# A change to a kernel

A Trainium2 kernel in Tile. Each change is traced through the code before it is run; then its result is given, and at the end why.

## The inputs

From the reference program:

~~~python
D_MODEL = 1024
BATCH = 1
SEQ = 1024
DEPTH = 2
N_MIXERS = 2
N_A_LAYERS = (DEPTH + 1) // 2
N_B_LAYERS = DEPTH // 2
RMS_EPS = 1e-6
LRU_WIDTH = D_MODEL
LRU_HEADS = 4
LRU_BLOCK = LRU_WIDTH // LRU_HEADS
CONV_WIDTH = 4
LRU_C = 8.0
RWKV_HEAD = 64
RWKV_HEADS = D_MODEL // RWKV_HEAD
DECAY_LORA = 64
AAA_LORA = 64
GATE_LORA = 128
RWKV_GN_EPS = 64e-5
MEM_LEN = 256
MEM_HEADS = 4
MEM_HEAD_DIM = D_MODEL // MEM_HEADS
D_FF = 4 * D_MODEL
kernel_name = "hybrid_rglru_rwkv7_memxattn"
~~~

The reference program's inputs, by name, type and shape:

~~~text
x: float32 [1, 1024, 1024]
mem: float32 [1, 256, 1024]
ln_gains: float32 [2, 6, 1024]
mem_norm: float32 [1024]
a_conv_w: float32 [1, 4, 1024]
a_conv_b: float32 [1, 1024]
a_w_in: float32 [1, 1024, 2048]
a_b_in: float32 [1, 2048]
a_gate_w: float32 [1, 2, 4, 256, 256]
a_gate_b: float32 [1, 2, 4, 256]
a_lambda: float32 [1, 1024]
a_w_out: float32 [1, 1024, 1024]
a_b_out: float32 [1, 1024]
b_mu: float32 [1, 6, 1024]
b_w_rkv: float32 [1, 3, 1024, 1024]
b_w0: float32 [1, 1024]
b_w1: float32 [1, 1024, 64]
b_w2: float32 [1, 64, 1024]
b_a0: float32 [1, 1024]
b_a1: float32 [1, 1024, 64]
b_a2: float32 [1, 64, 1024]
b_g1: float32 [1, 1024, 128]
b_g2: float32 [1, 128, 1024]
b_k_k: float32 [1, 1024]
b_k_a: float32 [1, 1024]
b_r_k: float32 [1, 16, 64]
b_gn_g: float32 [1, 1024]
b_gn_b: float32 [1, 1024]
b_w_o: float32 [1, 1024, 1024]
c_w_q: float32 [2, 1024, 1024]
c_w_kv: float32 [2, 1024, 2048]
c_w_o: float32 [2, 1024, 1024]
m_w_up: float32 [2, 1024, 4096]
m_w_down: float32 [2, 4096, 1024]
~~~

## The kernel

This version passes the check below. Parts that the changes do not touch are left out, as marked.

~~~python
from contextlib import ExitStack
import concourse.bass as bass
import concourse.tile as tile
from concourse import mybir
from concourse.masks import make_identity
F32 = mybir.dt.float32
F32R = mybir.dt.float32r
AF = mybir.ActivationFunctionType
ALU = mybir.AluOpType
AX = mybir.AxisListType
PSUM = bass.MemoryType.PSUM
DRAM = bass.MemoryType.DRAM
BUFS = {"u": 45}
LATE = 2
FETCH = (0, 2)
HALVES = 6
START = (1, 2, 2)
UP = (2, 2)
DOWN = (2, 2)
DSUMS = {"t1": ((0, 0), (0, 1), (0, 0)), "t2": ((0, 0), (1, 1), (0, 0)),
         "t3": ((0, 1), (1, 1), (0, 1)), "t4": ((1, 0), (1, 0), (0, 0))}
ROOM = {"w": 2}
D = 1024
KT = 8
EPS = 1e-6
class Nothing:
    def __getattr__(self, name):
        return self
    def __getitem__(self, key):
        return self
    def __call__(self, *a, **k):
        return self
    def __iter__(self):
        return iter([self, self])
class Net:
    def __init__(self, ctx, tc, I, plan=None):
        self.rec = plan is None
        self.plan = [] if self.rec else plan
        self.taken = self.loaded = self.split_done = 0
        self.raws, self.parts, self.rows = {}, {}, {}
        self.later, self.between = [], []
        self.depth, self.ahead = 2, 3
        self.I = I
        self.n = 0
        if self.rec:
            self.tc = self.nc = self.ctx = Nothing()
            ctx = tc = Nothing()
        else:
            self.tc, self.nc, self.ctx = tc, tc.nc, ctx
        self.cpool = ctx.enter_context(tc.tile_pool(name="cp", bufs=1))
        self.up = ctx.enter_context(tc.tile_pool(name="up", bufs=1))
        self.zp = ctx.enter_context(tc.tile_pool(name="zp", bufs=1))
        self.sp = ctx.enter_context(tc.tile_pool(name="sp", bufs=24))
        self.pstack = None
        self.psum_layout(4, 0)
        self.dp = ctx.enter_context(tc.tile_pool(name="dp", bufs=1, space=DRAM))
        nc = self.nc
        self.ident = self.const([128, 128], "ident")
        if not self.rec:
            make_identity(nc, self.ident)
        self.nhalf = self.const([128, 16], "nhalf")
        nc.gpsimd.memset(self.nhalf, -0.5)
        self.mem = [self.unit() for _ in range(2)]
        for i, t in enumerate(self.mem):
            nc.sync.dma_start(t, I["mem"][0, i * 128:i * 128 + 128, :])
        self.cols()
        self.cols_fill(nc.scalar, 128)
    def pin(self, ins):
        return self.tc.keep_in_program_order(ins)
    def nm(self, s):
        self.n += 1
        return f"{s}{self.n}"
    def const(self, shape, name):
        return self.cpool.tile(shape, F32, name=name, tag=name)
    def unit(self, dt=F32, tag="u"):
        return self.up.tile([128, 1024], dt, name=self.nm(tag), tag=tag, bufs=BUFS[tag])
    def half_big(self, shape, dt=F32):
        return self.zp.tile([128] + shape, dt, name=self.nm("z"), tag="z", bufs=2)
    def big(self, shape=(8, 512)):
        return [self.half_big(list(shape)) for _ in range(2)]
    def small(self, n=4):
        return self.sp.tile([128, 4], F32, name=self.nm("s"), tag="s")[:, :n]
    def psum_layout(self, two, one):
        if self.rec:
            self.pp = self.pq = Nothing()
            return
        if self.pstack is not None:
            self.pstack.close()
        self.pstack = self.ctx.enter_context(ExitStack())
        pool = lambda n, b: self.pstack.enter_context(self.tc.tile_pool(name=self.nm(n), bufs=b, space=PSUM))
        self.pp = pool("pp", two) if two else None
        self.pq = pool("pq", one) if one else None
    def psum(self):
        return self.pp.tile([128, 1024], F32, name=self.nm("p"), tag="p")
    def bank(self):
        return self.pq.tile([128, 512], F32, name=self.nm("q"), tag="q")
    def dram(self, shape, dt=F32):
        n = self.nm("d")
        return self.dp.tile(shape, dt, name=n, tag=n)
    def cols(self):
        nc, I = self.nc, self.I
        self.col_rows = rows = []
        self.coli = {}
        pos = 0
        self.colt = self.const([128, 328], "colt")
        def add(name, ap, n):
            nonlocal pos
            rows.append((ap.rearrange("a (k p) -> (a k) p", p=128), pos, n * 8))
            self.coli[name] = pos
            pos += n * 8
# ... lines 111 to 126 left out
    def cols_fill(self, queue, upto):
        nc = self.nc
        t = self.unit()
        start = self.col_rows[0][1]
        o = 0
        while self.col_rows and self.col_rows[0][1] + self.col_rows[0][2] <= upto:
            ap, pos, n = self.col_rows.pop(0)
            queue.dma_start(t[o:o + n, 0:128], ap)
            o += n
        p = self.part()
        nc.tensor.transpose(p[:, :o], t[:o, 0:128], self.ident[:o, :o])
        nc.vector.tensor_copy(self.colt[:, start:start + o], p[:, :o])
    def col(self, name, k):
        i = self.coli[name] + k
        return self.colt[:, i:i + 1]
    def colv(self, name, n=8):
        i = self.coli[name]
        return self.colt[:, i:i + n]
    def bcast(self, row):
        t = self.unit()
        self.nc.sync.dma_start(t, row.partition_broadcast(128))
        return t
    def split(self, src, h=None, l=None, view=None, eng=None):
        h = self.unit(F32R) if h is None else h
        l = self.unit(F32R) if l is None else l
        hv, lv = (h, l) if view is None else (view(h), view(l))
        self.nc.scalar.copy(hv, src)
        (eng or self.nc.vector).tensor_tensor(lv, src, hv, ALU.subtract)
        return h, l
    def load(self, desc):
# ... lines 157 to 193 left out
    def take(self, desc):
        if self.rec:
            self.plan.append(desc)
            return Nothing() if desc[0] in "dab" else (Nothing(), Nothing())
# ... lines 198 to 204 left out
        self.advance(i)
        return self.parts.pop(i)
    def within(self, i, j, room):
        return j < len(self.plan) and sum(ROOM.get(e[0], 1) for e in self.plan[i + 1:j + 1]) <= room
    def advance(self, i):
        while self.split_done < self.loaded and self.within(i, self.split_done, self.depth):
            j = self.split_done
            raw = self.raws.pop(j)
            kind = self.plan[j][0]
            if kind == "w":
# ... lines 215 to 224 left out
    def part(self):
        return self.bank() if self.pq is not None else self.psum()[:, 0:512]
    def halves(self):
        if self.pq is not None:
            return [self.bank() for _ in range(2)]
        p = self.psum()
        return [p[:, 0:512], p[:, 512:1024]]
    def wf(self, w, f):
        return self.take(("f", w[:, f * 128:f * 128 + 128]))
    def wk(self, rows):
        return self.take(("k", rows if isinstance(rows, list) else [rows]))
    def mm3(self, o, a, b, first, last, **kw):
        ah, al = a
        bh, bl = b
        mm = self.nc.tensor.matmul
        mm(o, ah, bh, start=first, stop=False, **kw)
        mm(o, ah, bl, start=False, stop=False, **kw)
        mm(o, al, bh, start=False, stop=last, **kw)
    def rstd(self, src, junk, n=D, eps=EPS, ss=None):
        nc = self.nc
        if ss is None:
            ss = self.small(1)
            nc.scalar.activation(junk, src, AF.Square, accum_out=ss)
        v = self.small(1)
        nc.gpsimd.tensor_scalar(v, ss, 1.0 / n, eps, ALU.mult, ALU.add)
        r = self.small(1)
        nc.gpsimd.tensor_tensor(r, v, self.nhalf[:, :1], ALU.pow)
        return r
    def prenorm_tile(self, x):
        o = self.unit()
        r = self.rstd(x, o)
        self.nc.vector.tensor_scalar(o, x, r, None, ALU.mult)
        return o
    def half(self, n=512, tiles=None):
        m = 1024 // n
        c = KT // m
        tiles = [self.unit(F32R) for _ in range(2 * c)] if tiles is None else tiles
        h, l = tiles[:c], tiles[c:]
        at = lambda t, k: t[k // m][:, (k % m) * n:(k % m) * n + n]
        return [(at(h, k), at(l, k)) for k in range(KT)]
    def transpose_in(self, xs, g, raw=None, dst=None):
# ... lines 266 to 268 left out
        for k in range(KT):
# ... lines 270 to 276 left out
            nc.scalar.activation(h, o, AF.Copy, scale=gc)
            if raw is not None:
                nc.scalar.activation(raw(k), o, AF.Copy, scale=gc)
            if raw is not None and k % 2:
                nc.gpsimd.tensor_tensor(l, raw(k), h, ALU.subtract)
            else:
                nc.vector.scalar_tensor_tensor(l, o, gc, h, ALU.mult, ALU.subtract)
        return dst
    def combine_in(self, xs, hf, g, B):
# ... lines 286 to 296 left out
        def parts(name, ts, big=False):
            if big:
                z = self.half_big([4, 1024], F32R)
                st = [z[:, i, :] for i in range(4)]
            else:
                st = [self.unit(F32R) for _ in range(4)]
            for i, t in enumerate(ts):
                self.split(t, st[i], st[2 + i])
            at = lambda o, k: st[o + k // 2][:, (k % 2) * 512:(k % 2) * 512 + 512]
            B[name] = [(at(0, k), at(2, k)) for k in range(4)]
        r = lambda h, j: [raw[h, 2 * j + i] for i in range(2)]
        if hf == 0:
            parts("b11", r(0, 0), True)
# ... lines 310 to 326 left out
    def combine_w(self, two, first):
# ... lines 328 to 330 left out
        s, t = self.unit(), self.unit()
        sub = lambda o, x, y: nc.gpsimd.tensor_tensor(o, x, y, ALU.subtract)
        nc.gpsimd.tensor_tensor(s[:, a], f1[:, a], f1[:, b], ALU.add)
        sub(s[:, b], s[:, a], f0[:, a])
# ... lines 335 to 344 left out
    def combine_d(self, name, g):
        f = self.rows[g]
        if name in DSUMS:
            o, x, y = DSUMS[name]
            for i in range(2):
                self.nc.gpsimd.tensor_tensor(f[o][i], f[x][i], f[y][i], ALU.subtract)
            return [self.split(f[o][0]), self.split(f[o][1], eng=self.nc.gpsimd)]
        return [self.split(t) for t in f[{"b11": (0, 0), "b21": (1, 0), "b22": (1, 1)}[name]]]
    def product(self, o, a, b, first, last):
        h, l = a
        for k in range(4):
            ks = slice(k * 128, k * 128 + 128)
            self.mm3(o, (h[:, ks], l[:, ks]), b[k], first and k == 0, last and k == 3, skip_group_check=True)
    def cphase(self, w, n, B, func, evac, ahead=2):
        nc = self.nc
        a, b = slice(0, 512), slice(512, 1024)
        st = {}
        def begin(i):
            two, first = self.take(("w", w, i))
            h, l = first
            x, z = self.part(), self.part()
            c0, c1 = self.unit(), self.unit()
            self.product(x, (h[:, a], l[:, a]), B["b11"], True, False)
            nc.scalar.copy(c0[:, a], x)
            self.product(z, (h[:, b], l[:, b]), B["b21"], True, True)
            nc.vector.tensor_add(c0[:, a], c0[:, a], z)
            st[i] = x, c0, c1, two, first
        def finish(i):
            x, c0, c1, two, first = st[i]
            st[i] = x, [], c0, c1, self.combine_w(two, first)
        def p6(x, y, c0, c1, A):
            self.product(x, A["s2"], B["t2"], False, False)
            nc.scalar.copy(c0[:, b], x)
        def p5(x, y, c0, c1, A):
            y.append(self.part())
            self.product(y[0], A["s1"], B["t1"], True, False)
            nc.scalar.copy(c1[:, b], y[0])
        def p7(x, y, c0, c1, A):
            self.product(x, A["s3"], B["t3"], False, False)
            nc.vector.tensor_add(c1[:, b], c1[:, b], x)
        def p3(x, y, c0, c1, A):
            self.product(y[0], A["s4"], B["b22"], False, True)
            nc.vector.tensor_add(c0[:, b], c0[:, b], y[0])
        def p4(x, y, c0, c1, A):
            self.product(x, A["a22"], B["t4"], False, True)
            nc.scalar.activation(c1[:, a], x, func)
        def end(i):
            c0, c1 = st.pop(i)[2:4]
            nc.scalar.activation(c0, c0, func)
            nc.scalar.activation(c1[:, b], c1[:, b], func)
            behind.append(evac(i, c0, c1))
        behind = []
        def rest():
            while behind:
                behind.pop(0)()
        def together(two, mid=lambda: None):
            for i in two:
                if i == n - 1:
                    self.depth, self.ahead = 0, 0
                begin(i)
                finish(i)
            mid()
            for step in (p5, p6, p7, p3, p4):
                for i in two:
                    step(*st[i])
            for i in two:
                end(i)
# ... lines 412 to 438 left out
    def tile_of(self, z):
        return lambda tt: z[tt // 4][:, :, (tt % 4) * 128:(tt % 4) * 128 + 128]
    def tphase(self, rows, z, post):
        zs = {}
        def zsplit(tt):
            if tt < 8:
                zs[tt] = self.split(z(tt), view=lambda t: t.rearrange("p (k t) -> p k t", t=128))
# ... lines 446 to 459 left out
    def catch_up(self):
        while self.later:
            self.later.pop(0)()
    def tail(self, grow, xsrc, xdst, nextg, raw=None, last=False, combine=False):
        nc = self.nc
        gb = self.bcast(grow)
# ... lines 466 to 468 left out
        def turn(xs, hf):
            if combine:
                return self.combine_in(xs, hf, nextg, xt)
            xt.append(self.transpose_in(xs, nextg, None if raw is None else (lambda k: raw[hf][:, k, :])))
        todo, held = {}, {}
        def fetch(tt):
            if tt < 8 and tt not in held:
                held[tt] = self.unit()
                nc.sync.dma_start(held[tt], xsrc[tt * 128:tt * 128 + 128, :])
# ... lines 478 to 498 left out
                def third():
                    nc.vector.tensor_scalar(o, x, rn, None, ALU.mult)
                    st["xs"].append(o)
                    if tt % 4 == 3:
                        self.later.append(lambda xs=st["xs"]: turn(xs, tt // 4))
                        st["xs"] = []
                todo[tt, 2] = third
            todo[tt, 1] = second
        def post(tt, src, ss=None):
            self.catch_up()
            first(tt, src, ss)
            for t, n in ((tt - 1, 1), (tt - 2, 2)) + (((tt, 1), (tt - 1, 2), (tt, 2)) if tt == 7 or mlp and tt == 3 else ()):
                if (t, n) in todo:
                    todo.pop((t, n))()
        return post, xt
    def head(self, x, g, raw=None, beside=(0, 0)):
        xt = []
        ts = [self.unit() for _ in range(8)]
        for i, t in enumerate(ts):
            self.nc.sync.dma_start(t, x[i * 128:i * 128 + 128, :])
        for hf in range(2):
            xs = [self.prenorm_tile(t) for t in ts[hf * 4:hf * 4 + 4]]
            self.memkv(0, beside[hf])
            xt.append(self.transpose_in(xs, g, None if raw is None else (lambda k: raw[hf][:, k, :])))
        return xt
    def lncol(self, layer, i):
        return self.coli["ln"] + (layer * 6 + i) * 8
# ... lines 526 to 540 left out
    def rglru(self, xt, post):
# ... lines 542 to 547 left out
        def u_head(hd):
            def evac(f, p):
                k = f - 8
                u = self.unit()
                nc.scalar.activation(u, p, AF.Identity, bias=self.col("b_in", f))
                c = self.unit()
                cw = lambda tap: self.col("conv_w", tap * 8 + k)
                nc.vector.tensor_scalar(c, u, cw(3), self.col("conv_b", k), ALU.mult, ALU.add)
                for s in (1, 2, 3):
                    nc.vector.scalar_tensor_tensor(c[:, s:], u[:, :1024 - s], cw(3 - s), c[:, s:], ALU.mult, ALU.add)
                conv[k] = (c, *self.split(c))
            self.fphase(w_in, [8 + 2 * hd, 9 + 2 * hd], xt, evac)
# ... lines 560 to 592 left out
        def y_tiles(fs):
            def evac(f, p):
                y = self.unit()
                nc.scalar.activation(y, p, AF.Gelu_apprx_tanh, bias=self.col("b_in", f))
                ys[f] = y
            self.fphase(w_in, fs, xt, evac)
        def mix(f):
            y, h = ys.pop(f), hs.pop(f)
            for hf in range(2):
                s = slice(hf * 512, hf * 512 + 512)
                nc.vector.tensor_mul(z[hf][:, f, :], y[:, s], h[:, s])
# ... lines 604 to 608 left out
        for f in range(4, 8):
            y_tiles([f])
            mix(f)
        bb = self.bcast(I["a_b_out"][0])
        def post_b(tt, p):
            t = self.unit()
            nc.vector.tensor_add(t, p, bb)
            post(tt, t)
        w = I["a_w_out"][0]
        self.tphase([w[k * 128:k * 128 + 128, :] for k in range(KT)], self.tile_of(z), post_b)
    def memory(self):
        nc, I = self.nc, self.I
        ts = self.mem
        self.mtd = self.dram([4, 128, 1024])
        self.kvd = [self.dram([8, 128, 512]) for _ in range(2)]
        self.kv_done = [0, 0]
        self.kv_store = None
        tiles = [self.unit(F32R) for _ in range(4)]
        self.mt = self.half(256, tiles)
        self.transpose_in([self.prenorm_tile(t) for t in ts], self.coli["mem_norm"], dst=self.mt)
        self.mt_tiles = tiles
    def memory_out(self):
        for i, t in enumerate(self.mt_tiles):
            self.pin(self.nc.sync.dma_start(self.mtd[i], t.bitcast(F32)))
    def memory_again(self):
        tiles = [self.unit(F32R) for _ in range(4)]
        for i, t in enumerate(tiles):
            self.nc.gpsimd.dma_start(t, self.mtd[i])
        self.mt = self.half(256, tiles)
    def memkv(self, layer, n):
        nc, w = self.nc, self.I["c_w_kv"][layer]
        for i in range(self.kv_done[layer], self.kv_done[layer] + n):
# ... lines 641 to 658 left out
            t = self.unit()
            nc.scalar.copy(t[:, 0:512], p)
            self.kv_flush()
            self.kv_store = self.kvd[layer][i], t
        self.kv_done[layer] += n
    def kv_flush(self):
        if self.kv_store is not None:
            d, t = self.kv_store
            self.pin(self.nc.sync.dma_start(d, t[:, 0:512]))
            self.kv_store = None
# ... lines 669 to 682 left out
    def xattn(self, layer, xt, post):
        nc, I = self.nc, self.I
        q = {}
        def evac(f, p):
            q[f] = self.split(p)
# ... lines 688 to 694 left out
        def scores(hd, hf):
# ... lines 696 to 708 left out
            e = self.unit()
            sm = self.small(4)
            for i in range(4):
                s = slice(i * 256, i * 256 + 256)
                nc.scalar.activation(e[:, s], p[:, s], AF.Exp, bias=mx[:, i:i + 1], scale=1.0 / 16.0, accum_out=sm[:, i:i + 1])
            nc.vector.reciprocal(sm, sm)
            for i in range(4):
                s = slice(i * 256, i * 256 + 256)
                nc.vector.tensor_scalar(e[:, s], e[:, s], sm[:, i:i + 1], None, ALU.mult)
            return e
        def flip(e):
            p = self.psum()
            for mt in range(2):
                for i in range(4):
                    nc.tensor.transpose(p[:, mt * 512 + i * 128:mt * 512 + i * 128 + 128],
                                        e[:, i * 256 + mt * 128:i * 256 + mt * 128 + 128], self.ident)
            return self.split(p)
        def values(hd, hf, pt):
            ph, pl = pt
            p = self.psum()
            for j in range(2):
                c = slice(hd * 256 + j * 128, hd * 256 + j * 128 + 128)
                for mt in range(2):
                    s = slice(mt * 512, mt * 512 + 512)
                    vh, vl = vt[mt]
                    self.mm3(p[:, j * 512:j * 512 + 512], (vh[:, c], vl[:, c]), (ph[:, s], pl[:, s]), mt == 0, mt == 1)
            nc.scalar.copy(z[hf][:, 2 * hd:2 * hd + 2, :], p.rearrange("p (j t) -> p j t", t=512))
        steps = [(hd, hf) for hd in range(4) for hf in range(2)]
        es, pts = {}, {}
        for i in range(len(steps) + 2):
            if i < len(steps):
                es[i] = scores(*steps[i])
            if 1 <= i <= len(steps):
                pts[i - 1] = flip(es.pop(i - 1))
            if i >= 2:
                values(*steps[i - 2], pts.pop(i - 2))
        w = I["c_w_o"][layer]
        self.tphase([w[k * 128:k * 128 + 128, :] for k in range(KT)], self.tile_of(z), post)
    def mlp(self, layer, xt, raw, post, late=None):
        nc, I = self.nc, self.I
        up, down = I["m_w_up"][layer], I["m_w_down"][layer]
        self.spill = spill = [self.dram([128, 7, 4, 512]) for _ in range(4)]
        half = lambda t: t.rearrange("p (e c) -> p e c", e=2)
        def out(i, c0, c1):
            to = spill[i // 4][:, :, i % 4, :]
# ... lines 754 to 757 left out
            def sums():
                r11, r21 = [half(c0)[:, e] for e in range(2)]
                r12, r22 = [half(c1)[:, e] for e in range(2)]
                st = [self.unit() for _ in range(2)]
                s1, s2, s3, s4 = [half(t)[:, e] for t in st for e in range(2)]
                tt = nc.gpsimd.tensor_tensor
                tt(s1, r21, r22, ALU.add)
                tt(s2, s1, r11, ALU.subtract)
                nc.gpsimd.dma_start(to[:, 3:5], half(st[0]))
                tt(s3, r11, r21, ALU.subtract)
                tt(s4, r12, s2, ALU.subtract)
                nc.gpsimd.dma_start(to[:, 5:7], half(st[1]))
# ... lines 770 to 776 left out
        left, right = slice(0, 512), slice(512, 1024)
        steps = (("p1", 0, "b11", "x", True, False, ((0, left, True),)),
                 ("p2", 1, "b21", "z", True, True, ((0, left, False),)),
                 ("p5", 3, "t1", "y", True, False, ((1, right, True),)),
# ... lines 781 to 784 left out
        W = lambda g: self.take(("d", down[g * 1024:g * 1024 + 1024, :], g))
        W(0)
        for g in range(4):
            if late and g >= LATE:
                late.pop(0)()
            ps = {}
            for n, (name, qa, qb, bank, begins, ends, to) in enumerate(steps):
                if n == 5 and g < 3:
                    W(g + 1)
                A = self.take(("a", g, qa))
                B = self.take(("b", qb, g))
                for p in range(4):
                    if begins:
                        ps[bank, p] = self.bank()
                    o = ps[bank, p]
                    for j in range(4):
                        at = slice((j % 2) * 512 + p * 128, (j % 2) * 512 + p * 128 + 128)
                        bt = slice((j % 2) * 512, (j % 2) * 512 + 512)
                        self.mm3(o, [t[:, at] for t in A[j // 2]], [t[:, bt] for t in B[j // 2]],
                                 begins and j == 0, ends and j == 3, skip_group_check=True)
                    for e, s, new in to:
                        to_ = acc[e][:, p, s]
                        if new and g == 0:
                            nc.scalar.copy(to_, o)
                        else:
                            nc.vector.tensor_add(to_, to_, o)
                    if g == 3 and name == "p3":
                        post(p, acc[0][:, p, :])
                    if g == 3 and name == "p7" and layer == 1 and p == 3:
                        sq = [self.small(1) for _ in range(2)]
                        nc.scalar.activation(self.unit()[:, right], acc[1][:, 3, right], AF.Square, accum_out=sq[0])
                    if g == 3 and name == "p4":
                        if layer == 1 and p == 3:
                            nc.scalar.activation(self.unit()[:, left], acc[1][:, 3, left], AF.Square, accum_out=sq[1])
                            nc.gpsimd.tensor_tensor(sq[0], sq[0], sq[1], ALU.add)
                            post(7, acc[1][:, 3, :], sq[0])
                        else:
                            post(4 + p, acc[1][:, p, :])
                if g == 0 and n == 1:
                    rest()
SO, ST, ML, ME = (2, 5, 7, 10), (6, 7, 8, 11), (10, 9, 11, 14), (12, 10, 13, 16)
DA = (2, 1)
LD = 6
POST = lambda nc: nc.vector
LC = 0.5 * 0.6065306597126334
def rwkv_consts(self):
    nc = self.nc
    c = self.const
    self.omu = c([128, 48], "omu")
    nc.vector.tensor_scalar(self.omu, self.colv("mu", 48), -1.0, 1.0, ALU.mult, ALU.add)
    self.w0h = c([128, 8], "w0h")
    nc.vector.tensor_scalar(self.w0h, self.colv("w0"), 0.5, None, ALU.mult)
    self.a0h = c([128, 8], "a0h")
    nc.vector.tensor_scalar(self.a0h, self.colv("a0"), 0.5, None, ALU.mult)
    self.kah = c([128, 8], "kah")
    nc.vector.tensor_scalar(self.kah, self.colv("k_a"), 0.5, None, ALU.mult)
    self.kam = c([128, 8], "kam")
    nc.vector.tensor_scalar(self.kam, self.colv("k_a"), -1.0, 1.0, ALU.mult, ALU.add)
    self.ind = c([128, 2], "ind")
    nc.gpsimd.memset(self.ind, 0.0)
    nc.gpsimd.memset(self.ind[0:64, 0:1], 1.0)
    nc.gpsimd.memset(self.ind[64:128, 1:2], 1.0)
    self.id64 = c([128, 64], "id64")
    nc.vector.tensor_add(self.id64, self.ident[:, 0:64], self.ident[:, 64:128])
    self.mask1 = c([128, 128], "mask1")
    nc.gpsimd.memset(self.mask1, 1.0)
    self.mask2 = c([128, 64], "mask2")
    nc.gpsimd.memset(self.mask2, 1.0)
    for h in range(2):
        r = slice(h * 64, h * 64 + 64)
        nc.gpsimd.affine_select(self.mask1[r, 0:64], self.mask1[r, 0:64], pattern=[[1, 64]], base=0,
                                channel_multiplier=-1, compare_op=ALU.is_ge, fill=0.0)
        nc.gpsimd.affine_select(self.mask2[r, :], self.mask2[r, :], pattern=[[1, 64]], base=-1,
                                channel_multiplier=-1, compare_op=ALU.is_ge, fill=0.0)
    self.db = c([128, 256], "db")
    self.pc = c([128, 128], "pc")
    self.ones = c([128, 128], "ones")
    nc.gpsimd.memset(self.ones, 0.0)
# ... lines 863 to 879 left out
def rwkv_lora_weights(self, parts):
# ... lines 881 to 885 left out
    for w, mu, n in parts:
# ... lines 887 to 889 left out
        for dst, m in ((now, self.omu[:, mu * 8:mu * 8 + 8]), (prev, self.colt[:, i:i + 8])):
            nc.vector.tensor_tensor(dst.rearrange("p (k c) -> p k c", c=128)[:, :, cs], rv[:, :, cs],
                                    m.unsqueeze(2).broadcast_to([128, 8, n]), ALU.mult)
        o += n
    return [self.split(t) for t in (prev, now)]
def rwkv_early(self):
    rwkv_consts(self)
    I = self.I
    return rwkv_lora_weights(self, [(I["b_w1"][0], 1, 64), (I["b_a1"][0], 4, 64)])
def rwkv_gate(self):
    return rwkv_lora_weights(self, [(self.I["b_g1"][0], 5, 128)])
def rwkv(self, X, xt, lw_wa, lw_g, post):
# ... lines 902 to 904 left out
    Vd = self.dram([1024, 2, 512])
    XTd = self.dram([128, 8, 1024])
    G1d, G2d = (self.dram([128, 8, 1024]) for _ in range(2))
    Pd = self.dram([1024, 1024])
# ... lines 909 to 913 left out
    self.psum_layout(2, 4)
    maps = [(lw_wa, self.unit(), self.unit()), (lw_g, self.unit(), self.unit())]
    raw = self.unit()
    nc.sync.dma_start(raw[0:64, :], I["b_w2"][0])
    nc.sync.dma_start(raw[64:128, :], I["b_a2"][0])
    wa2 = self.split(raw)
    xk = []
    for hf in range(2):
        o = hf * 512
        for lw, sh, hid in maps:
            ps = [self.bank() for _ in range(2)]
            for (wh, wl), p in zip(lw, ps):
                for k in range(KT):
                    ks = slice(k * 128, k * 128 + 128)
                    self.mm3(p, (wh[:, ks], wl[:, ks]), xt[hf][k], k == 0, k == KT - 1)
            nc.scalar.copy(sh[:, o:o + 512], ps[0])
            nc.vector.tensor_add(hid[:, o + 1:o + 512], ps[1][:, 1:], sh[:, o:o + 511])
            if hf:
                nc.vector.tensor_add(hid[:, 512:513], ps[1][:, 0:1], sh[:, 511:512])
            else:
                nc.vector.tensor_copy(hid[:, 0:1], ps[1][:, 0:1])
        if hf:
            h = maps[0][2]
            nc.scalar.activation(h[0:64, :], h[0:64, :], AF.Tanh)
            hwa = self.split(h)
        self.catch_up()
        xk.append(rwkv_make_mix(self, X, 2, hf))
    h = maps[1][2]
    nc.scalar.activation(h, h, AF.Tanh, scale=0.5)
    nc.vector.tensor_scalar(h, h, 0.5, 0.5, ALU.mult, ALU.add)
    nc.sync.dma_start(hgd, h)
    d01 = self.unit()
    nc.gpsimd.memset(d01, 1.0)
    nc.gpsimd.memset(d01[:, ::64], 0.0)
    ch = lambda t: t.rearrange("p (c t) -> p c t", t=64)
    hr = [slice(0, 64), slice(64, 128)]
    dk, st_k, mg, sol, ld, sm = {}, {}, {}, {}, {}, {}
    def decay(f):
        cs = slice(f * 128, f * 128 + 128)
        c1 = lambda t: t[:, f:f + 1]
        lw, a = self.unit(), self.unit()
        for t, r, b in ((lw, slice(0, 64), self.w0h), (a, slice(64, 128), self.a0h)):
            for hf in range(2):
                s = slice(hf * 512, hf * 512 + 512)
                p = self.bank()
                self.mm3(p, (wa2[0][r, cs], wa2[1][r, cs]), (hwa[0][r, s], hwa[1][r, s]), True, True)
                nc.scalar.activation(t[:, s], p, AF.Tanh, bias=c1(b), scale=0.5)
        nc.vector.tensor_scalar(lw, lw, -LC, -LC, ALU.mult, ALU.add)
        nc.vector.tensor_scalar(a, a, 0.5, 0.5, ALU.mult, ALU.add)
        IP = self.unit()
        nc.vector.tensor_tensor_scan(IP, d01, lw, 0.0, ALU.mult, ALU.add)
        P = lw
        nc.scalar.activation(P, IP, AF.Exp)
        nc.scalar.activation(IP, IP, AF.Exp, scale=-1.0)
        nc.sync.dma_start(Pd[cs, :], P)
        nc.gpsimd.tensor_copy(self.pc.rearrange("p (c q) -> p c q", q=8)[:, :, f], P[:, 63::64])
        dk[f] = a, P, IP
    def prep(f, pk):
        cs = slice(f * 128, f * 128 + 128)
        c1 = lambda t: t[:, f:f + 1]
        a, P, IP = dk.pop(f)
        kk = self.unit()
        nc.scalar.activation(kk, pk, AF.Copy, scale=self.col("k_k", f))
        kp = self.unit()
        nc.vector.tensor_scalar(kp, a, self.col("k_a", f), c1(self.kam), ALU.mult, ALU.add)
        nc.vector.tensor_mul(kp, kp, pk)
        sq = self.unit()
        nc.scalar.activation(sq, kk, AF.Square)
        nc.vector.tensor_mul(a, a, kk)
        at = kk
        nc.vector.scalar_tensor_tensor(ch(at)[:, :, 1:], ch(kk)[:, :, 1:], -1.0, ch(P)[:, :, :63], ALU.mult, ALU.mult)
        nc.vector.tensor_scalar(at[:, ::64], kk[:, ::64], -1.0, None, ALU.mult)
        nc.sync.dma_start(MVd[:, f, 0, :], at)
        nc.vector.tensor_mul(a, a, IP)
        nc.vector.tensor_mul(kp, kp, IP)
        for h in range(2):
            nc.sync.dma_start(STd[hr[h], f, h, :], a[hr[h], :])
            nc.sync.dma_start(STd[hr[h], f, 1 - h, :], kp[hr[h], :])
        st_k[f] = sq, a, at
    def sums(f):
        ps = sm[f] = self.bank()
        for tt in range(8):
            self.between.append(lambda tt=tt: mm(ps[:, tt * 2:tt * 2 + 2], st_k[f][0][:, tt * 128:tt * 128 + 128], self.ind,
                                                 start=True, stop=True))
    def gram(f):
        sq, a, at = st_k.pop(f)
        ps = sm.pop(f)
        d2 = self.sp.tile([128, 16], F32, name=self.nm("d2"), tag="d2", bufs=3)
        nc.vector.tensor_scalar(d2.rearrange("p (h t) -> p h t", h=2), ps[:, 0:16].rearrange("p (t h) -> p h t", h=2), 1e-24, None, ALU.max)
        nc.vector.reciprocal(d2, d2)
        for par in range(2):
            for h in range(2):
                nc.sync.dma_start(self.db[h * 64:h * 64 + 64, f * 16 + par * 8:f * 16 + par * 8 + 8],
                                  d2[par * 64:par * 64 + 64, h * 8:h * 8 + 8])
        mt = self.unit()
        dv = self.db[:, f * 16:f * 16 + 16].rearrange("p (a t) -> p t a", a=2)
        for e in range(2):
            pg = self.bank()
            for c in range(8):
                s = slice(c * 64, c * 64 + 64)
                sc = slice(e * 512 + c * 64, e * 512 + c * 64 + 64)
                for h in range(2):
                    rs = slice(h * 64, h * 64 + 64)
                    mm(pg[rs, s], a[rs, sc], at[rs, sc], start=True, stop=True)
            nc.vector.tensor_tensor(mt[:, e * 512:e * 512 + 512].rearrange("p (t a i) -> p t a i", a=2, i=64),
                                    pg.rearrange("p (t a i) -> p t a i", a=2, i=64),
                                    dv[:, e * 4:e * 4 + 4].unsqueeze(3).broadcast_to([128, 4, 2, 64]), ALU.mult)
        for h in range(2):
            for b in range(2):
                rs = slice(h * 64 + b * 32, h * 64 + b * 32 + 32)
                nc.sync.dma_start(Ld[f // 2, b, f % 2, h].rearrange("c s t -> s c t"), ch(mt)[rs, :, b * 32:b * 32 + 32])
            nc.sync.dma_start(Mod[f, h], ch(mt)[h * 64:h * 64 + 32, :, 32:64])
    def solve(q):
        L, xt_, tmp = (self.unit() for _ in range(3))
        nc.sync.dma_start(L, Ld[q].rearrange("b q h c s t -> (b q h c) (s t)"))
        Lv = L.rearrange("p (s t) -> p s t", t=32)
        nc.gpsimd.memset(xt_, 0.0)
        nc.gpsimd.memset(xt_[:, ::33], 1.0)
        xv_ = xt_.rearrange("p (j t) -> p j t", t=32)
        for s in range(31):
            n, m = s + 1, 31 - s
            tv = tmp[:, :n * m].rearrange("p (j t) -> p j t", t=m)
            nc.gpsimd.tensor_tensor(tv, xv_[:, 0:n, s:s + 1].broadcast_to([128, n, m]),
                                    Lv[:, s:s + 1, s + 1:].broadcast_to([128, n, m]), ALU.mult)
            nc.gpsimd.tensor_tensor(xv_[:, 0:n, s + 1:], xv_[:, 0:n, s + 1:], tv, ALU.add)
        nc.gpsimd.tensor_copy(tmp[0:64].rearrange("p (s j) -> p s j", j=32), xt_[0:64].rearrange("p (j s) -> p s j", s=32))
        sol[q] = xt_, tmp
    def solve_store(q):
        xt_, tmp = sol.pop(q)
        nc.sync.dma_start(Xd[q].rearrange("b q h c s t -> (b q h c) (s t)"), xt_)
        nc.sync.dma_start(Xnd[2 * q:2 * q + 2].rearrange("q h c s t -> (q h c) (s t)"), tmp[0:64])
    def merge_load(q):
        for f in (2 * q, 2 * q + 1):
            XT = self.unit()
            nc.gpsimd.memset(XT, 0.0)
            XN = self.unit()
            xc = ch(XT)
            for h in range(2):
                for b in range(2):
                    rs = slice(h * 64 + b * 32, h * 64 + b * 32 + 32)
                    nc.sync.dma_start(xc[rs, :, b * 32:b * 32 + 32], Xd[q, b, f % 2, h].rearrange("c s t -> s c t"))
                nc.sync.dma_start(XN[h * 64:h * 64 + 32, 0:512].rearrange("p (c t) -> p c t", t=32), Xnd[f, h].rearrange("c s t -> s c t"))
                nc.sync.dma_start(XN[h * 64:h * 64 + 32, 512:1024].rearrange("p (c t) -> p c t", t=32), Mod[f, h])
            mg[f] = XN, XT
    def merge(q):
        for f in (2 * q, 2 * q + 1):
            XN, XT = mg.pop(f)
            xc = ch(XT)
            r0 = [slice(h * 64, h * 64 + 32) for h in range(2)]
            r1 = [slice(h * 64 + 32, h * 64 + 64) for h in range(2)]
            ps = self.bank()
            for c in range(16):
                s = slice(c * 32, c * 32 + 32)
                for h in range(2):
                    mm(ps[r1[h], s], XN[r0[h], 512 + c * 32:544 + c * 32], XN[r0[h], s], start=True, stop=True, tile_position=(h * 64, h * 64 + 32))
            for h in range(2):
                nc.scalar.copy(XN[r1[h], 512:1024], ps[r1[h], :])
            ps = self.bank()
            for c in range(16):
                s = slice(c * 32, c * 32 + 32)
                for h in range(2):
                    mm(ps[r0[h], s], XN[r1[h], 512 + c * 32:544 + c * 32], xc[r1[h], c, 32:64],
                       start=True, stop=True, tile_position=(h * 64 + 32, h * 64))
            for h in range(2):
                nc.scalar.copy(xc[r0[h], :, 32:64], ps[r0[h], :].rearrange("p (c t) -> p c t", t=32))
            nc.sync.dma_start(XTd[:, f, :], XT)
    def aside(step):
        for fn, steps in ((solve_store, ST), (merge, ME), (merge_load, ML), (solve, SO)):
            if step in steps:
                fn(steps.index(step))
    self.depth, self.ahead = DA
    xr, xv = [], []
    for f in range(8):
        decay(f)
        if f == 7:
            self.later.append(lambda: xr.append(rwkv_make_mix(self, X, 0, 0)))
        if f:
            sums(f - 1)
        self.fphase(I["b_w_rkv"][0, 1], [f], xk, prep)
        if f:
            gram(f - 1)
        aside(f)
    xr.append(rwkv_make_mix(self, X, 0, 1))
    def early(f):
        ld[f] = self.unit()
        nc.sync.dma_start(ld[f], Pd[f * 128:f * 128 + 128, :])
    def evac_r(f, p):
        r = ld.pop(f)
        nc.vector.tensor_mul(r, r, p)
        nc.sync.dma_start(MVd[:, f, 1, :], r)
    turns = [[f] for f in range(6)] + [[6, 7]]
    for fs in turns:
        for f in fs:
            early(f)
        if len(fs) > 1:
            self.later.append(lambda: xv.append(rwkv_make_mix(self, X, 3, 0)))
        if fs[0] == 0:
            sums(7)
        self.fphase(I["b_w_rkv"][0, 0], fs, xr, evac_r)
        if fs[0] == 0:
            gram(7)
        aside(8 + fs[0])
    xv.append(rwkv_make_mix(self, X, 3, 1))
    lowr = self.half_big([4, 1024], F32R)
    raw = self.unit()
    nc.sync.dma_start(raw, hgd)
# ... lines 1120 to 1124 left out
    def evac_v(f, p):
        cs = slice(f * 128, f * 128 + 128)
        vt = self.unit()
        nc.scalar.copy(vt, p)
        pr, kp = ld.pop(f)
        nc.vector.scalar_tensor_tensor(pr, pr, self.col("r_k", f), kp, ALU.mult, ALU.mult)
        if f % 2 == 0:
            vk[:] = [self.unit() for _ in range(2)]
        for e in range(2):
            pt = self.bank()
            for i in range(4):
                tt = e * 4 + i
                nc.tensor.transpose(pt[:, i * 128:i * 128 + 128], vt[:, tt * 128:tt * 128 + 128], self.ident)
            nc.scalar.copy(vk[e].rearrange("p (t h g i) -> p t h g i", h=2, g=2, i=64)[:, :, :, f % 2, :],
                           pt.rearrange("p (t h i) -> p t h i", h=2, i=64))
            if f % 2:
# ... lines 1141 to 1156 left out
    def early(f):
        cs = slice(f * 128, f * 128 + 128)
        ld[f] = [self.unit() for _ in range(2)]
        nc.sync.dma_start(ld[f][0], MVd[:, f, 1, :])
        for h in range(2):
            nc.sync.dma_start(ld[f][1][hr[h], :], STd[hr[h], f, 1 - h, :])
    svv = lambda t: t.rearrange("p (h q i) -> p q h i", q=8, h=2)
    heads = [(q, h) for q in range(4) for h in range(2)]
    cst, prs, z, mvb = {}, {}, [], []
    def load(n):
# ... lines 1167 to 1185 left out
        xu = self.unit().rearrange("p (q t) -> p q t", t=128)
        nc.sync.dma_start(xu, XTd[:, :, ts])
        pcs = self.unit().rearrange("p (e q t) -> p e q t", e=2, q=8)
        for e in range(2):
            c, cs = 2 * n + e, slice(e * 64, e * 64 + 64)
            cst[c] = dict(st=[t[:, e] for t in sts], mv=mv[:, :, :, :, cs], xt=xu[:, :, cs],
                          pcs=pcs[:, e], pcc=self.pc[:, c * 8:c * 8 + 8].unsqueeze(2), gts=[])
    def load_late(n):
        if n >= 8:
# ... lines 1195 to 1207 left out
    def scan_scale(c):
        if c >= 15:
            return
        s = cst[c]
        s["sc"] = self.unit()
        scv = s["sc"].rearrange("p (q w t) -> p q w t", q=8, w=2)
        for g in range(2):
            qs = slice(4 * g, 4 * g + 4)
            nc.gpsimd.tensor_tensor(scv[:, qs], s["st"][g], s["pcc"][:, qs].unsqueeze(3).broadcast_to([128, 4, 2, 64]), ALU.mult)
    def scan_gram(c, groups):
        if c >= 16:
            return
        s = cst[c]
        for g in groups:
# ... lines 1222 to 1227 left out
            for h in range(2):
                o = hr[1 - h]
                nc.vector.tensor_tensor(gt[o, :, h, 0:64], pv[o, :, h, 0:64],
                                        self.mask2[o].unsqueeze(1).broadcast_to([64, 2, 64]), ALU.mult)
                nc.scalar.copy(gt[hr[h], :, h, 0:64], s["mv"][hr[h], 2 * g:2 * g + 2, h, 0, :])
            nc.vector.tensor_tensor(gt[:, :, :, 64:128], pv[:, :, :, 64:128],
                                    self.mask1[:, 0:64].unsqueeze(1).unsqueeze(1).broadcast_to([128, 2, 2, 64]), ALU.mult)
            if c < 15:
                if g % 2 == 0:
                    s["tp"] = self.bank().rearrange("p (q h i) -> p q h i", q=4, h=2)
                tp = s["tp"][:, 2 * (g % 2):2 * (g % 2) + 2]
                for pp in range(2):
                    q = 2 * g + pp
                    nc.tensor.transpose(tp[:, pp].rearrange("p h i -> p (h i)"), s["sc"][:, q * 128:q * 128 + 128], self.ident)
                nc.scalar.copy(gt[:, :, :, 128:192], tp)
            s["gts"].append(gt)
    yq = lambda t: t.rearrange("p (q i) -> p q i", i=64)
    over = lambda t: t.unsqueeze(2).broadcast_to([128, 8, 64])
    def post_mean(c):
        s = cst[c]
        s["n"] = mean, var = [self.sp.tile([128, 8], F32, name=self.nm("g8"), tag="g8", bufs=8) for _ in range(2)]
        nc.vector.tensor_reduce(mean, yq(s["y"][:, 0:512]), op=ALU.add, axis=AX.X)
        nc.gpsimd.tensor_scalar(mean, mean, -1.0 / 64, 0.0, ALU.mult, ALU.add)
    def post_var(c):
        s = cst[c]
        y = s["y"]
        mean, var = s["n"]
        nc.vector.tensor_tensor(yq(y[:, 0:512]), yq(y[:, 0:512]), over(mean), ALU.add)
        self.pin(nc.scalar.activation(y[:, 512:1024], y[:, 0:512], AF.Square))
        nc.vector.tensor_reduce(var, yq(y[:, 512:1024]), op=ALU.add, axis=AX.X)
        nc.gpsimd.tensor_scalar(var, var, 1.0 / 64, 64e-5, ALU.mult, ALU.add)
        nc.gpsimd.tensor_tensor(var, var, self.nhalf[:, :8], ALU.pow)
    def post_norm(c):
        s = cst[c]
        y = s["y"]
        mean, var = s["n"]
        POST(nc).tensor_tensor(yq(y[:, 0:512]), yq(y[:, 0:512]), over(var), ALU.mult)
    def flip_out(c):
        s = cst.pop(c)
        y, (g1, g2) = s["y"], s["gs"]
        p = self.part()
        for q in range(4):
            nc.tensor.transpose(p[:, q * 128:q * 128 + 128], y[:, q * 128:q * 128 + 128], self.ident)
        if c % 2 == 0:
            z.append(self.unit().rearrange("p (k t) -> p k t", t=128))
        t = slice((c % 2) * 64, (c % 2) * 64 + 64)
        o = z[-1][:, :, t]
        nc.vector.tensor_mul(o, p.rearrange("p (k t) -> p k t", t=64), g1[:, :, t])
        nc.gpsimd.tensor_add(o, o, g2[:, :, t])
# ... lines 1277 to 1291 left out
    for c in range(16):
# ... lines 1293 to 1297 left out
        dbv = self.db[:, 0:128].rearrange("p (q a t) -> p q a t", a=2, t=8)[:, :, c % 2, c // 2:c // 2 + 1]
        gt_of = lambda q: gts[q // 2][:, q % 2]
        W, U, S, wsb = [], [], [], []
        y = self.unit()
        yp = self.bank()
        Y = yp.rearrange("p (q i) -> p q i", i=64)
        for m in range(2):
# ... lines 1305 to 1309 left out
            w_ = y[:, 512 + m * 256:768 + m * 256].rearrange("p (q i) -> p q i", i=64)
            nc.scalar.copy(w_, W[m])
            wsb.append(w_)
            for q, h in heads:
                mm(Y[hr[h], m * 4 + q, :], mv[:, m * 4 + q, h, 1, :], sv[:, m * 4 + q, h, :],
                   start=(m == 0 and q == 0), stop=False)
            if c < 15:
                for h in range(2):
                    nc.gpsimd.tensor_tensor(pcs[hr[h], m * 4:m * 4 + 4, :], sv[hr[h], m * 4:m * 4 + 4, h, :],
                                            pcc[hr[h], m * 4:m * 4 + 4].broadcast_to([64, 4, 64]), ALU.mult)
        scan_scale(c + 1)
        scan_gram(c + 1, (0, 1))
# ... lines 1322 to 1325 left out
        for m in range(2):
# ... lines 1327 to 1329 left out
            for h in range(2):
                nc.vector.tensor_tensor(sv[hr[h], qs, h, :], U[m][hr[h]], dbv[hr[h], qs].broadcast_to([64, 4, 64]), ALU.mult)
        scan_gram(c + 1, (2,))
        if c < 15:
# ... lines 1334 to 1342 left out
        for m in range(2):
            for q, h in heads:
                mm(Y[hr[h], m * 4 + q, :], gt_of(m * 4 + q)[:, h, 64:128], sv[:, m * 4 + q, h, :], start=False,
                   stop=(m == 1 and q == 3))
        nc.scalar.copy(y[:, 0:512], yp)
        s["y"] = y
        post_mean(c)
    post_var(15)
    post_norm(15)
    self.psum_layout(4, 0)
    self.later += [lambda: flip_out(14), lambda: flip_out(15)]
    w = I["b_w_o"][0]
    rows = []
    for q in range(4):
        for h in range(2):
            rows.append([w[(2 * q + pp) * 128 + h * 64:(2 * q + pp) * 128 + h * 64 + 64, :] for pp in range(2)])
    self.tphase(rows, lambda tt: z[tt], post)
def network(net, I, out):
    x = [I["x"][0]] + [net.dram([1024, 1024]) for _ in range(5)] + [out[0]]
    early = []
    g = lambda l, i: I["ln_gains"][l, i]
    net.memory()
    net.memkv(0, START[0])
# ... lines 1366 to 1372 left out
    for l in range(2):
# ... lines 1374 to 1382 left out
        else:
            post, nxt = net.tail(g(1, 5), x[5], x[6], None, last=True)
        net.mlp(l, xt, raw, post, [lambda: early.append(rwkv_early(net)), lambda: early.append(rwkv_gate(net))] if l == 0 else None)
def kernel(**inputs):
    import numpy as np
    import concourse.bacc as bacc
    from concourse.bass_utils import run_bass_kernel_spmd
    nc = bacc.Bacc("TRN2", target_bir_lowering=False, num_devices=1, dynamic_dma_scratch_size=2048)
    arrays, I = {}, {}
    for name in inputs:
        a = np.ascontiguousarray(inputs[name])
        arrays["in_" + name] = a
        I[name] = nc.dram_tensor("in_" + name, a.shape, mybir.dt.from_np(a.dtype), kind="ExternalInput").ap()
    out = nc.dram_tensor("out", (1, 1024, 1024), F32, kind="ExternalOutput").ap()
# ... lines 1397 to 1404 left out
~~~

## The check

Each version is built for the chip and then run in the instruction-level simulator with its race detector on. The run must end, and the outputs must be finite and agree with the reference within bounds. A version can fail by a data race, a semaphore race, a deadlock, NaN or inf, wrong values, a read of memory that it has not written, or a refusal by the build. The simulator fills memory that was never written with NaN and refuses most reads of bytes that still belong to an earlier tile. Tile gives a tile its slot at its first write; tiles of one tag take their slots in the order in which the code first writes them, while other ready work may be reordered; a deadlock over slots is found when the kernel is built.

## Change 1, to the kernel above

~~~diff
--- before.py
+++ after.py
@@ -1,4 +1,4 @@
-from contextlib import ExitStack
+from contextlib import ExitStack, contextmanager
 import concourse.bass as bass
 import concourse.tile as tile
 from concourse import mybir
@@ -67,6 +67,14 @@
         self.cols_fill(nc.scalar, 128)
     def pin(self, ins):
         return self.tc.keep_in_program_order(ins)
+    @contextmanager
+    def behind(self):
+        with ExitStack() as stack:
+            if not self.rec:
+                last = {i.engine: i for i in self.nc.cur_bb.bb.instructions}
+                for i in last.values():
+                    stack.enter_context(self.tc.issue_after(i))
+            yield
     def nm(self, s):
         self.n += 1
         return f"{s}{self.n}"
@@ -822,7 +830,9 @@
                             post(4 + p, acc[1][:, p, :])
                 if g == 0 and n == 1:
                     rest()
-SO, ST, ML, ME = (2, 5, 7, 10), (6, 7, 8, 11), (10, 9, 11, 14), (12, 10, 13, 16)
+SL, SO, ST = (6, 7, 9, 11), (7, 8, 10, 12), (12, 10, 12, 14)
+ML, ME, MS = (13, 11, 13, 15), (14, 12, 14, 16), (15, 13, 15, 17)
+SE = [lambda nc: nc.gpsimd] + [lambda nc: nc.vector] * 3
 DA = (2, 1)
 LD = 6
 POST = lambda nc: nc.vector
@@ -947,7 +957,7 @@
     nc.gpsimd.memset(d01[:, ::64], 0.0)
     ch = lambda t: t.rearrange("p (c t) -> p c t", t=64)
     hr = [slice(0, 64), slice(64, 128)]
-    dk, st_k, mg, sol, ld, sm = {}, {}, {}, {}, {}, {}
+    dk, st_k, mg, sol, ld, sm, xts = {}, {}, {}, {}, {}, {}, {}
     def decay(f):
         cs = slice(f * 128, f * 128 + 128)
         c1 = lambda t: t[:, f:f + 1]
@@ -966,7 +976,7 @@
         nc.scalar.activation(P, IP, AF.Exp)
         nc.scalar.activation(IP, IP, AF.Exp, scale=-1.0)
         nc.sync.dma_start(Pd[cs, :], P)
-        nc.gpsimd.tensor_copy(self.pc.rearrange("p (c q) -> p c q", q=8)[:, :, f], P[:, 63::64])
+        nc.scalar.copy(self.pc.rearrange("p (c q) -> p c q", q=8)[:, :, f], P[:, 63::64])
         dk[f] = a, P, IP
     def prep(f, pk):
         cs = slice(f * 128, f * 128 + 128)
@@ -979,13 +989,13 @@
         nc.vector.tensor_mul(kp, kp, pk)
         sq = self.unit()
         nc.scalar.activation(sq, kk, AF.Square)
-        nc.vector.tensor_mul(a, a, kk)
+        nc.gpsimd.tensor_tensor(a, a, kk, ALU.mult)
         at = kk
         nc.vector.scalar_tensor_tensor(ch(at)[:, :, 1:], ch(kk)[:, :, 1:], -1.0, ch(P)[:, :, :63], ALU.mult, ALU.mult)
         nc.vector.tensor_scalar(at[:, ::64], kk[:, ::64], -1.0, None, ALU.mult)
         nc.sync.dma_start(MVd[:, f, 0, :], at)
-        nc.vector.tensor_mul(a, a, IP)
-        nc.vector.tensor_mul(kp, kp, IP)
+        nc.gpsimd.tensor_tensor(a, a, IP, ALU.mult)
+        nc.gpsimd.tensor_tensor(kp, kp, IP, ALU.mult)
         for h in range(2):
             nc.sync.dma_start(STd[hr[h], f, h, :], a[hr[h], :])
             nc.sync.dma_start(STd[hr[h], f, 1 - h, :], kp[hr[h], :])
@@ -1023,23 +1033,26 @@
                 rs = slice(h * 64 + b * 32, h * 64 + b * 32 + 32)
                 nc.sync.dma_start(Ld[f // 2, b, f % 2, h].rearrange("c s t -> s c t"), ch(mt)[rs, :, b * 32:b * 32 + 32])
             nc.sync.dma_start(Mod[f, h], ch(mt)[h * 64:h * 64 + 32, :, 32:64])
-    def solve(q):
-        L, xt_, tmp = (self.unit() for _ in range(3))
+    def solve_load(q):
+        sol[q] = [self.unit() for _ in range(3)]
+        L, xt_, tmp = sol[q]
         nc.sync.dma_start(L, Ld[q].rearrange("b q h c s t -> (b q h c) (s t)"))
-        Lv = L.rearrange("p (s t) -> p s t", t=32)
         nc.gpsimd.memset(xt_, 0.0)
         nc.gpsimd.memset(xt_[:, ::33], 1.0)
+    def solve(q):
+        L, xt_, tmp = sol[q]
+        eng = SE[q](nc)
+        Lv = L.rearrange("p (s t) -> p s t", t=32)
         xv_ = xt_.rearrange("p (j t) -> p j t", t=32)
         for s in range(31):
             n, m = s + 1, 31 - s
             tv = tmp[:, :n * m].rearrange("p (j t) -> p j t", t=m)
-            nc.gpsimd.tensor_tensor(tv, xv_[:, 0:n, s:s + 1].broadcast_to([128, n, m]),
-                                    Lv[:, s:s + 1, s + 1:].broadcast_to([128, n, m]), ALU.mult)
-            nc.gpsimd.tensor_tensor(xv_[:, 0:n, s + 1:], xv_[:, 0:n, s + 1:], tv, ALU.add)
-        nc.gpsimd.tensor_copy(tmp[0:64].rearrange("p (s j) -> p s j", j=32), xt_[0:64].rearrange("p (j s) -> p s j", s=32))
-        sol[q] = xt_, tmp
+            eng.tensor_tensor(tv, xv_[:, 0:n, s:s + 1].broadcast_to([128, n, m]),
+                              Lv[:, s:s + 1, s + 1:].broadcast_to([128, n, m]), ALU.mult)
+            eng.tensor_tensor(xv_[:, 0:n, s + 1:], xv_[:, 0:n, s + 1:], tv, ALU.add)
+        eng.tensor_copy(tmp[0:64].rearrange("p (s j) -> p s j", j=32), xt_[0:64].rearrange("p (j s) -> p s j", s=32))
     def solve_store(q):
-        xt_, tmp = sol.pop(q)
+        L, xt_, tmp = sol.pop(q)
         nc.sync.dma_start(Xd[q].rearrange("b q h c s t -> (b q h c) (s t)"), xt_)
         nc.sync.dma_start(Xnd[2 * q:2 * q + 2].rearrange("q h c s t -> (q h c) (s t)"), tmp[0:64])
     def merge_load(q):
@@ -1076,11 +1089,15 @@
                        start=True, stop=True, tile_position=(h * 64 + 32, h * 64))
             for h in range(2):
                 nc.scalar.copy(xc[r0[h], :, 32:64], ps[r0[h], :].rearrange("p (c t) -> p c t", t=32))
-            nc.sync.dma_start(XTd[:, f, :], XT)
+            xts[f] = XT
+    def merge_store(q):
+        for f in (2 * q, 2 * q + 1):
+            nc.sync.dma_start(XTd[:, f, :], xts.pop(f))
     def aside(step):
-        for fn, steps in ((solve_store, ST), (merge, ME), (merge_load, ML), (solve, SO)):
+        for fn, steps in ((merge_store, MS), (merge, ME), (merge_load, ML), (solve_store, ST), (solve, SO), (solve_load, SL)):
             if step in steps:
-                fn(steps.index(step))
+                with self.behind():
+                    fn(steps.index(step))
     self.depth, self.ahead = DA
     xr, xv = [], []
     for f in range(8):
~~~

### Trace

1. The diff, hunk by hunk.
 - Import: `contextmanager` is added.
 - `behind()`: a new method that enters `issue_after` on the last traced instruction of each engine.
 - Tables: `SL, SO, ST`, `ML, ME, MS` and `SE` replace four tuples. They hold step numbers for q = 0..3.
 - `xts` dict: holds merged `XT` tiles (tag "u").
 - `decay`: the copy into `self.pc` moves from gpsimd to scalar.
 - `prep`: three SBUF multiplies move from vector to gpsimd.
 - `solve` splits into `solve_load` (L, xt_, tmp of tag "u", a DMA from `Ld[q]`, memsets) and `solve` on engine `SE[q]`.
 - `merge` no longer stores to `XTd`; the new `merge_store` does.
 - `aside`: six functions instead of four, each inside `self.behind()`.

2. Is `behind` sound in the recording pass and as a name? With `self.rec` true the `if not self.rec` body is skipped and it only yields. `cphase` has a local list called `behind`, while the new method is reached as `self.behind`, so the two do not collide. Each edge points to an instruction traced earlier on the same engine, so it follows code order, the order in which "u" tiles are first written. These edges alone make no cycle. Whether `cur_bb.bb.instructions` is the right list inside Tile cannot be read here.

3. Are the moved engine operations legal? `nc.scalar.copy(self.pc...[:, :, f], P[:, 63::64])` is SBUF to SBUF: 16 elements each side, F32. P is written by the scalar `Exp` before it. The gpsimd multiplies take `a`, `kk`, `IP`, `kp`, all from `self.unit()`, so SBUF. The one PSUM operand, `pk`, stays on vector in `nc.vector.tensor_mul(kp, kp, pk)`. The Trainium skill says GpSimd cannot touch PSUM, and none of these does. `a` is multiplied by `kk` before `at = kk` is overwritten by `scalar_tensor_tensor`; that is a write-after-read across engines which Tile tracks. Legal and ordered.

4. Is `solve` on vector legal? `tv` is n*m elements: s=0 gives n=1, m=31, 31 elements; s=15 gives 16*16=256; s=30 gives 31*1=31. All fit the 1024 of `tmp`. The inputs L and xt_ both start at partition 0. The add is in place with identical patterns. `tmp` is rewritten afterwards by `tensor_copy`, in order through Tile. Nothing wrong.

5. Does each `solve_load(q)` follow the writes of `Ld[q]`? `gram(f)` writes `Ld[f // 2]`. `gram(f - 1)` runs at loop trip f before `aside(f)`.
 - q=0 needs gram 0 and 1 (trips 1, 2); SL gives 6.
 - q=1 needs gram 2 and 3 (trips 3, 4); SL gives 7.
 - q=2 needs gram 4 and 5 (trips 5, 6); SL gives 9.
 - q=3 needs gram 6 (trip 7) and gram 7 (the r loop with fs[0]==0, before `aside(8)`); SL gives 11.
 All are written first.

6. Does each stage run once for every q? The dispatcher is
 `if step in steps:` then `fn(steps.index(step))`.
 `tuple.index` returns the first position only, and one call is made per function per step. So each tuple must hold four different values.
 - Old tuples: SO (2,5,7,10), ST (6,7,8,11), ML (10,9,11,14), ME (12,10,13,16). All different.
 - New SL (6,7,9,11) and SO (7,8,10,12): all different.
 - New ST (12,10,12,14): 12 stands at positions 0 and 2.
 - New ML (13,11,13,15): 13 at 0 and 2.
 - New ME (14,12,14,16): 14 at 0 and 2.
 - New MS (15,13,15,17): 15 at 0 and 2.

7. By hand through the steps that matter.
 - aside(9): `solve_load(2)`, so sol[2] is set.
 - aside(10): `solve_store(1)` (index of 10 in ST is 1), `solve(2)`.
 - aside(11): `merge_load(1)`, `solve_load(3)`.
 - aside(12): `merge(1)`; `solve_store`: ST.index(12) = 0, so q=0; `solve(3)`.
 - aside(13): `merge_store(1)`; `merge_load(0)`.
 - aside(14): `merge(0)`; `solve_store(3)`.
 - aside(15), from the left-out part: `merge_store(0)`; `merge_load(3)`.
 - 16 and 17: `merge(3)`, `merge_store(3)`. The old ME needed 16, so that call exists; a call for 17 is in left-out lines and cannot be checked.
 No step gives q=2 for solve_store, merge_load, merge or merge_store. sol[2] is never popped.

8. Does Python raise because of that? For q=2 nothing is popped from `mg` or `xts`; `mg[4]`, `mg[5]`, `xts[4]`, `xts[5]` never exist and are never asked for, since `merge(2)` and `merge_store(2)` are not called. There is no KeyError in either pass. The "u" tiles of sol[2] see their last access in `solve(2)` and are released from accesses, so the omission pins no slot.

9. Who then writes `XTd[:, 4]` and `XTd[:, 5]`? The only printed writer is `nc.sync.dma_start(XTd[:, f, :], xts.pop(f))` with f in (2q, 2q+1). For q in 0, 1, 3 that gives f = 0, 1, 2, 3, 6, 7. Columns f = 4 and 5 of the `[128, 8, 1024]` DRAM tile have no writer. Could a left-out line write them? The diff removed the sole store in `merge` and did not touch the left-out lines; in the earlier version that store covered all eight f, so another writer would have had no purpose.

10. Who reads them? `xu = self.unit().rearrange("p (q t) -> p q t", t=128)` and `nc.sync.dma_start(xu, XTd[:, :, ts])` take all eight q planes, 4 and 5 included, for every n. `cst[c]` then carries `xt=xu[:, :, cs]` into the scan. The first such load reads DRAM bytes that nothing wrote; the simulator holds NaN there. `Xd[2]` and `Xnd[4:6]` are also unwritten, but their only readers, in `merge_load(2)`, never run.

11. Slots elsewhere: sol tiles of several q live longer and `xts` holds two tiles one step longer, against 45 slots. Total live tiles cannot be formed, because `load`, `fphase` and others are left out. No printed line shows a cycle.

12. Weighing. Steps 6 to 10 give a certain fault on every schedule: duplicated step numbers make `index` drop q=2, so a quarter of `XTd` is never written, yet the scan load reads it. A deadlock over slots at build is only possible, with no line that shows it. The forecast is that the build goes through and the run fails at the read of never-written `XTd[:, 4:6]`. If that DMA is let through, the same bytes appear as NaN in the scan's products, the second choice.

Verdict before the run: it reads memory that it has not written, or goes out of bounds (chance of passing: 3 in 100).

### Result

The version produced NaN or inf.

~~~text
NonfiniteError: d1590_9998 has 32768 nan elements, 25%
~~~

## Trying a fix

Steps 6 to 10 found it: q=2 is dropped, so `XTd` planes 4 and 5 stay unwritten. One `xu` load spans 128*8*128 = 131072 elements; two planes hold 32768, the message's 25%. `d1590_9998` is likely `XTd`. Distinct step numbers restore every call with fewer simultaneous tiles.

~~~diff
--- before.py
+++ after.py
@@ -831,6 +831,6 @@
                 if g == 0 and n == 1:
                     rest()
-SL, SO, ST = (6, 7, 9, 11), (7, 8, 10, 12), (12, 10, 12, 14)
-ML, ME, MS = (13, 11, 13, 15), (14, 12, 14, 16), (15, 13, 15, 17)
+SL, SO, ST = (6, 7, 9, 11), (7, 8, 10, 12), (8, 10, 12, 14)
+ML, ME, MS = (9, 11, 13, 15), (10, 12, 14, 16), (11, 13, 15, 17)
 SE = [lambda nc: nc.gpsimd] + [lambda nc: nc.vector] * 3
 DA = (2, 1)
~~~

Every tuple now has four values, and q=0 runs 6 to 11 in stage order, so all eight planes get stored. The 25% implies that steps 15 and 17 ran before the load. Counting `sol`, `mg` and `xts`, aside(9) ends with 9 tiles instead of 7, aside(11) with 9 instead of 11; from 12 on q=2 takes q=0's place. Slots are the remaining risk, a small one. Chance of passing: 85 in 100.

The patched version passed the check.

The pass confirms that `XTd` is now fully written; the patched version was not run on a chip. The patch cures the fault. It gives up q=0's timing: store 12 to 8, load 13 to 9, merge 14 to 10, last store 15 to 11. "fewer simultaneous tiles" fails at `aside(9)`: the three dicts then hold 10 tiles (`sol` 6, `mg` 4) against 9, all in `sol`. At the end of `aside(11)` they hold 10 against 13, so the counts given in the try do not match the dicts, in which `sol` keeps all three tiles of a `q` until `solve_store`. That steps 15 and 17 run was inferred without their left-out calls. `steps.index(step)` still drops a repeated step.

## Why change 1 failed

The rule comes from the code: Python's `index` returns only the first position, so under `fn(steps.index(step))` no tuple may name one step twice. Before the change the same lookup was safe because the four values of each tuple differed.

A chip would be harmed too (not run): the code leaves those planes unwritten there as well, so the scan would use bytes that this kernel never wrote.

The trace in hindsight. The true cause was reached. Steps 6 and 7 decided it, by writing out the tuples and finding repeated values at positions 0 and 2; steps 9 and 10 followed the dropped q=2 to `XTd` and its read. Step 1 slips: it says that all the tables hold step numbers, but `SE` holds functions that return engines. The message reports the bytes as NaN, the form that step 12 put second, though likely in the `d` tile itself and not in the scan's products. The first result shows that the build went through, so step 11's slots and step 2's instruction list did not stop it. Step 7's `aside(15)` and its doubt about 17 rested on left-out lines; the patched version's pass bears out both calls, since q=2 and q=3 are stored there.

To carry over. When a schedule table is edited, check how its dispatcher looks entries up: with `steps.index(step)`, write out every tuple and confirm that no step number occurs twice, or trace which tiles the dropped entry would have written.
